# A change to a kernel

A Trainium2 kernel in raw Bass. Each change is traced through the code before it is run; then its result is given, and at the end why.

## The inputs

From the reference program:

~~~python
D_MODEL = 1024
BATCH = 1
SEQ = 256
DEPTH = 2
N_META = 16
EXPAND = 2
D_INNER = EXPAND * D_MODEL
BLOCK = 128
ROPE_THETA = 10000.0
EPS = 1e-6
NEG_INF = -1e30
MLA_HEADS = 8
MLA_Q_RANK = 384
MLA_KV_RANK = 256
MLA_NOPE = 128
MLA_ROPE = 64
MLA_QK = MLA_NOPE + MLA_ROPE
MLA_V = 128
MLA_WIDTH = MLA_HEADS * MLA_V
SWA_HEADS = 8
SWA_KV_HEADS = 2
SWA_REP = SWA_HEADS // SWA_KV_HEADS
SWA_HEAD_DIM = 128
SWA_WINDOW = 128
SWA_WIDTH = SWA_HEADS * SWA_HEAD_DIM
SWA_KV_WIDTH = SWA_KV_HEADS * SWA_HEAD_DIM
LRU_WIDTH = D_INNER
LRU_BLOCKS = 16
LRU_BLOCK_DIM = LRU_WIDTH // LRU_BLOCKS
LRU_C = 8.0
CONV_WIDTH = 4
CONV_PAD_LEFT = 2
CONV_PAD_RIGHT = 1
EVEN_SPLITS = (MLA_Q_RANK, MLA_KV_RANK, MLA_ROPE, SWA_WIDTH, SWA_KV_WIDTH, SWA_KV_WIDTH, D_INNER)
EVEN_IN = MLA_Q_RANK + MLA_KV_RANK + MLA_ROPE + SWA_WIDTH + 2 * SWA_KV_WIDTH + D_INNER
ODD_SPLITS = (LRU_WIDTH, D_INNER)
ODD_IN = LRU_WIDTH + D_INNER
N_EVEN = (DEPTH + 1) // 2
N_ODD = DEPTH // 2
CHUNK = 64
def setup_inputs(seed=0):
    out = dict(first_inputs(seed))
    for name, value in second_inputs(seed + 1).items():
        if name != "x":
            out[name + "_2"] = value
    return out
def setup_inputs(seed=0):
    import zlib
    import numpy as np
    out = dict(_drawn_inputs(seed))
    spreads = {}
    factors = {'norm_g': 7.154,
     'mla_g_q_lat': 8.0,
     'mla_g_kv_lat': 8.0,
     'mla_g_qn': 8.0,
     'mla_g_kn': 8.0,
     'swa_g_qn': 8.0,
     'swa_g_kn': 8.0,
     'swa_sink': 8.0,
     'lru_b_a': 64.0,
     'lru_b_x': 62.419,
     'lb_logits_2': 200.0,
     'hgrn_norm_2': 200.0,
     'lru_conv_b': 8.0,
     'ffn1_norm_2': 8.0,
     'ffn1_w_gate_2': 7.73,
     'ffn1_w_up_2': 7.203,
     'ffn1_w_down_2': 7.214,
     'mix_norm_2': 36.601,
     'pool_w_2': 5.001,
     'pool_scale_2': 51.553,
     'w_pool_proj_2': 4.983,
     'ffn2_norm_2': 8.0,
     'ffn2_w_gate_2': 7.696,
     'ffn2_w_up_2': 7.245,
     'ffn2_w_down_2': 7.247,
     'w_hgrn_proj_2': 3.05}
    for name, (base, spread) in spreads.items():
        noise = np.random.default_rng([zlib.crc32(name.encode()), seed]).standard_normal(out[name].shape)
        drawn = base * np.exp(spread * noise) if base else spread * noise
        out[name] = jnp.asarray(drawn.astype(out[name].dtype))
    for name, factor in factors.items():
        out[name] = (out[name] * factor).astype(out[name].dtype)
    return out
~~~

## The kernel

This version passes the check below. Parts that the changes do not touch are left out, as marked.

~~~python
from contextlib import ExitStack, contextmanager
import numpy as np
import concourse.bass as bass
from concourse import mybir
F32 = mybir.dt.float32
F32R = mybir.dt.float32r
U32 = mybir.dt.uint32
ALU = mybir.AluOpType
ACT = mybir.ActivationFunctionType
AX_X = mybir.AxisListType.X
P = 128
D = 1024
# ... lines 13 to 15 left out
T1 = N_META + SEQ
T2 = SEQ
EPS = 1e-6
# ... lines 19 to 96 left out
def odd_place(kind, n, q=0):
# ... lines 98 to 102 left out
NH = 8
# ... lines 104 to 118 left out
class Count:
    def __init__(self, eng, sem):
        self.eng, self.sem, self.base, self.k = eng, sem, 0, 0
    def up(self, ins):
        ins.then_inc(self.sem, 1)
        self.k += 1
    def wait(self):
        self.eng.wait_ge(self.sem, self.base + self.k)
    def step(self, ins):
        self.up(ins)
        self.wait()
# ... lines 130 to 138 left out
def program(nc, stream, x0, cols, rope, mats, band, levels, inv_count, out):
    slabs = stream.shape[0]
    ncols = cols.shape[1]
    with ExitStack() as ctx:
        def sb(name, shape, dt=F32):
            return ctx.enter_context(nc.sbuf_tensor(name, shape, dt))
        def sem(name):
            return ctx.enter_context(nc.semaphore(name))
        PS = ctx.enter_context(nc.psum_tensor("PS", [P, 8, 512], F32))
# ... lines 148 to 161 left out
        ones = sb("ones", [P, P])
        warm = sb("warm", [P, 2])
        lb = sb("lb", [P, 12, LAYERS, HEADS])
        sp = sb("sp", [P, 4, 32])
        rms = sb("rms", [P, 8])
        qscale = sb("qscale", [P, 2 * NH, 3])
# ... lines 168 to 173 left out
        work = sb("work", [P, 22464])
        taken = [0]
        def part(*dims):
            n = int(np.prod(dims))
            ap = work[:, taken[0]:taken[0] + n]
            taken[0] += n
            assert taken[0] <= work.shape[1], taken[0]
            if len(dims) == 2:
                return ap.rearrange("p (a b) -> p a b", a=dims[0])
            if len(dims) == 3:
                return ap.rearrange("p (a b c) -> p a b c", a=dims[0], b=dims[1])
            return ap
        QN, QR, KN, KR = part(NH, T1), part(4, T1), part(NH, T1), part(NH, T1)
        halves = part(2)
        QS, KS, G = part(NH, T1), part(2, T1), part(16, T1)
        PE_, SQPE, PER = part(T1), part(T1), part(T1)
        VM, VS = part(3, 1024), part(3, 256)
# ... lines 191 to 197 stand in the diff
        UR = zf[:, 6:8, :]
        ROT = [G[:, 12:14, :], G[:, 14:16, :]]
        zflat = zf[:, :, :].rearrange("p c t -> p (c t)")
        SB = [zflat[:, b * 3 * (T1 + 1):(b + 1) * 3 * (T1 + 1)].rearrange("p (a k) -> p a k", a=3) for b in range(2)]
        PT = [XG[:, :, :, :].rearrange("p a b t -> p (a b) t")[:, 0:3, :], TAB[:, 0:3, :]]
        maskR, identR = [hH[:, 0, :], hH[:, 1, :], hL[:, 0, :]], hL[:, 1, 0:P]
        MASK = work[:, at_xg + 3 * T1:at_xg + 6 * T1].rearrange("p (a t) -> p a t", a=3)
        taken[0] = 0
        XC = part(2, 4, T1)
        LA, LW, LI = part(2, 8, T1), part(2, 8, T1), part(2, 8, T1)
        GR, GS = part(2, 4, T2), part(4, T2)
        WL = part(WHOLE, SLAB)
        HS = zf[:, 0:2, :]
        taken[0] = 0
        lv = part(8, P)
        inv = part(4, T2)
        fz, Ee, Lg, Mx, Kt, Qt, Pf, Sf = (part(HD) for _ in range(8))
        Aa = part(2 * HEADS, P)
        Ab = Sf[:, 0:HEADS * P].rearrange("p (h s) -> p h s", s=P)
        V = Mx[:, :].rearrange("p (t n) -> p t n", t=2)
        og = part(HD)
        gt = part(16, T2)
        u, wa, wb = (part(4, POOL_PAD + T2) for _ in range(3))
        rsb, rsc = part(T2), part(2)
        nH, nL = YH[:, DC:2 * DC, :], YL[:, DC:2 * DC, :]
        dH, dL = YH[:, 0:4, 0:T2], YL[:, 0:4, 0:T2]
        pH, pL = YH[:, 4:8, 0:T2], YL[:, 4:8, 0:T2]
        M = fz
        landed = [sem(f"landed{i}") for i in range(RAW)]
        hi_ready, lo_ready, w_used = sem("hi_ready"), sem("lo_ready"), sem("w_used")
        x_loaded = [sem(f"x_loaded{j}") for j in range(4)]
        cols_loaded, ident_loaded, c_loaded, x_ready = sem("cols_loaded"), sem("ident_loaded"), sem("c_loaded"), sem("x_ready")
        consts, warm_ready, zeroed = sem("consts"), sem("warm_ready"), sem("zeroed")
        pair_ready = sem("pair_ready")
        sq_ready, ssq_ready, root_ready = sem("sq_ready"), sem("ssq_ready"), sem("root_ready")
        zf_ready, zhi_ready, zlo_ready = sem("zf_ready"), sem("zhi_ready"), sem("zlo_ready")
        sg_ready = sem("sg_ready")
        hf_ready, hhi_ready, hlo_ready = sem("hf_ready"), sem("hhi_ready"), sem("hlo_ready")
        dve_step, act_step, pool_step = sem("dve_step"), sem("act_step"), sem("pool_step")
        lb_d, lb_a = sem("lb_d"), sem("lb_a")
        tile_out, v_out = sem("tile_out"), sem("v_out")
        c2_loaded, u2_clear = sem("c2_loaded"), sem("u2_clear")
        job_out, m_loaded = sem("job_out"), sem("m_loaded")
# ... lines 241 to 247 stand in the diff
        sp_d, sp_a = sem("sp_d"), sem("sp_a")
        whole_landed, out_used = [sem(f"whole_landed{i}") for i in range(WHOLE)], sem("out_used")
        tap_done, xc_ready, lru_done, lru_out = sem("tap_done"), sem("xc_ready"), sem("lru_done"), sem("lru_out")
        gs_ready, gp_ready, li_ready, la_ready, tau_ready, sw_ready = sem("gs_ready"), sem("gp_ready"), sem("li_ready"), sem("la_ready"), sem("tau_ready"), sem("sw_ready")
        oy_ready = sem("oy_ready")
        fsig_ready, logsig_ready, mixf_ready = sem("fsig_ready"), sem("logsig_ready"), sem("mixf_ready")
        ksig_ready, ps_ready, ex_ready = sem("ksig_ready"), sem("ps_ready"), sem("ex_ready")
        m_ready, lv_done, a_ready = sem("m_ready"), sem("lv_done"), sem("a_ready")
        d_ready, dhi_ready, dlo_ready = sem("d_ready"), sem("dhi_ready"), sem("dlo_ready")
        phi_ready, plo_ready = sem("phi_ready"), sem("plo_ready")
        o_done, osq_ready, oss_done, odiag_ready, ospread_done, oms_ready, oroot_ready = sem("o_done"), sem("osq_ready"), sem("oss_done"), sem("odiag_ready"), sem("ospread_done"), sem("oms_ready"), sem("oroot_ready")
        hg_ready, ghi_ready, glo_ready = sem("hg_ready"), sem("ghi_ready"), sem("glo_ready")
        mf_ready, mhi_ready, mlo_ready = sem("mf_ready"), sem("mhi_ready"), sem("mlo_ready")
        sums_ready = sem("sums_ready")
        xhi_done, xlo_done, xsq_ready, xss_ready = sem("xhi_done"), sem("xlo_done"), sem("xsq_ready"), sem("xss_ready")
        xss_done, xroot_ready, rsb_ready = sem("xss_done"), sem("xroot_ready"), sem("rsb_ready")
        ga_ready, up_ready, f_out = sem("ga_ready"), sem("up_ready"), sem("f_out")
# ... lines 265 to 283 left out
        def odd(k):
            return Slab(0, 0).at(E_SLABS + k)
        def highs(s):
            return s.n + 1
        RING_SOURCE, WHOLE_SOURCE = odd_source()
        def ring(kind, n):
            return odd(RING_ORDER.index((kind, n)))
        def odd_bank(kind, n, q=0):
            return odd_place(kind, n, q)[0]
        J_KS, J_K, J_Q, J_V, J_VS, J_END = 6, 12, 24, 36, 42, 45
        J_QS = (8, 9, 10, 11, 20, 21, 22, 23)
        EVEN_SOURCE = even_source()
        UNITS = [("pe", 0), ("sk", 0), ("sq", 0), ("sq", 1), ("mk", 0), ("mk", 1), ("sq", 2), ("mk", 2), ("sq", 3)]
        UNITS += [("mq", 0), ("mk", 3), ("mq", 1), ("mq", 2), ("mq", 3)]
        UNIT_AT = (7, 9, 11, 13, 14, 16, 17, 18, 19, 21, 22, 23, 24, 25)
        KEYS = ("sk", "mk")
        def y_slot(n):
# ... lines 301 to 308 stand in the diff
            for j in range(4):
                sp.dma_start(X[:, 2 * j:2 * j + 2, :], x0[:, 2 * j:2 * j + 2, :]).then_inc(x_loaded[j], 16)
            sp.dma_start(raw[:, 0, :], stream[0]).then_inc(landed[0], 16)
            sp.dma_start(C[:], cols).then_inc(cols_loaded, 16)
            for s in range(1, RAW):
# ... lines 314 to 321 stand in the diff
            def load(n):
                sp.wait_ge(lo_ready, n - RAW + 1)
                if n < E_SLABS:
                    source = EVEN_SOURCE[n]
                elif n < E_SLABS + O_RING:
                    source = E_SLABS + RING_SOURCE[n - E_SLABS]
                else:
                    source = n + WHOLE_SLABS + (n >= second)
                sp.dma_start(raw[:, n % RAW, :], stream[source]).then_inc(landed[n % RAW], 16)
            def turns(a, b, behind):
                with sp.Fori(a, b) as turn:
                    for s in range(RAW):
                        sp.wait_ge(lo_ready, turn * RAW + s - RAW + 1)
                        sp.dma_start(raw[:, s, :], stream[turn * RAW + s + behind]).then_inc(landed[s], 16)
            for n in range(RAW, first * RAW):
                load(n)
            turns(first, second // RAW, WHOLE_SLABS)
# ... lines 339 to 343 left out
            for c in range(DC):
                sp.wait_ge(out_ready, c + 1)
                sp.dma_start(out[:, c, :], zf[:, c, 0:T2]).then_inc(stored, 16)
            sp.wait_ge(stored, 16 * DC)
        @block.gpsimd
        def _(pool):
            step = Count(pool, pool_step)
            pool.memset(ones[:], 1.0).then_inc(consts, 1)
            pool.memset(warm[:], 1.0).then_inc(warm_ready, 1)
            pool.memset(stat[:], 0.0).then_inc(consts, 1)
            pool.memset(qscale[:], 1.0).then_inc(consts, 1)
            pool.memset(halves, 0.0).then_inc(zeroed, 1)
            pool.memset(KR, 0.0).then_inc(zeroed, 1)
            pool.wait_ge(zeroed, 2)
            for a in range(2):
                pool.memset(halves[64 * a:64 * a + 64, a:a + 1], 1.0).then_inc(zeroed, 1)
            pool.memset(SQPE[64:128], 0.0).then_inc(zeroed, 1)
            pool.wait_ge(zeroed, 5)
            pool.memset(fixed[:, 0:1], EPS).then_inc(consts, 1)
            pool.wait_ge(uout_ready, len(UNITS))
# ... lines 364 to 376 left out
            step.up(pool.memset(wa[:], 0.0))
# ... lines 378 to 382 left out
            for lay in range(LAYERS):
# ... lines 384 to 388 left out
                for g in range(4):
                    w = (wa, wb)[g % 2]
                    step.up(pool.tensor_tensor(w[:, g, B0:], w[:, g, B0:], inv[:, g, :], ALU.mult))
                step.wait()
# ... lines 393 to 404 left out
        def _(act):
# ... lines 406 to 473 left out
            def mixer(lay, e):
# ... lines 475 to 483 left out
                def later(k, slab=True):
# ... lines 485 to 489 left out
                    elif k < M_OG:
                        last = act.activation(u[:, k - M_U, POOL_PAD:], at, ACT.Copy)
                    elif k < M_G:
# ... lines 493 to 516 left out
                for h in range(4):
                    step.up(act.activation(heads(Pf, h), heads(Lg, h), ACT.Abs, bias=lb[:, 10, lay, h:h + 1]))
                step.wait()
# ... lines 520 to 542 left out
                for j, m in enumerate(LEVELS):
# ... lines 544 to 581 left out
            def unit_squares(i):
                kind, j = UNITS[i]
                b, pair = i % 2, slice(2 * j, 2 * j + 2)
                act.wait_ge(job_out, {"pe": 6, "sk": J_KS + 2, "sq": J_QS[2 * j + 1] + 1, "mk": J_K + 2 * j + 2, "mq": J_Q + 2 * j + 6}[kind])
                if i >= 2:
                    act.wait_ge(uss_done, i - 1)
                turned = [k for k in range(i % 2, i, 2) if UNITS[k][0] != "mk"]
                if kind != "mk" and turned:
                    act.wait_ge(uout_ready, turned[-1] + 1)
                if kind == "pe":
                    act.activation(SQPE[0:64], PE_[0:64], ACT.Square)
                    last = act.activation(XG[:, b, 0, :], PE_[:], ACT.Copy, scale=C[:, C_KR:C_KR + 1])
                elif kind == "mk":
                    last = act.activation(usq[b][:, 0:2, :], KN[:, pair, :], ACT.Square)
                elif kind == "mq":
                    act.activation(usq[b][:, 0:2, :], QN[:, pair, :], ACT.Square)
                    act.activation(usq[b][:, 2, :], QR[:, j, :], ACT.Square)
                    last = act.activation(XG[:, b, 0, :], QR[:, j, :], ACT.Copy, scale=C[:, C_QR:C_QR + 1])
                else:
                    src, g = (KS[:, 0:2, :], C_SK) if kind == "sk" else (QS[:, pair, :], C_SQ)
# ... lines 602 to 607 stand in the diff
                    act.wait_ge(ums_ready, k + 1)
                    act.activation(UR, RT[:], ACT.Sqrt).then_inc(uroot_ready, 1)
            def even_layer():
                for i in range(5):
                    job(even(i), [(i, cf[:, i, :], P, T1)])
                act.wait_ge(job_out, 5)
                for c in range(5):
                    act.activation(csq[:, c, :], cf[:, c, :], ACT.Square).then_inc(csq_ready, 1)
                job(even(E_PE), [(5, PE_[:], P, T1)])
                act.wait_ge(css_done, 2)
                act.activation(RT[:, 0, :], PS[:, 0, 0:T1], ACT.Sqrt, bias=eps_col, scale=1.0 / 384)
                act.activation(RT[:, 1, :], PS[:, 1, 0:T1], ACT.Sqrt, bias=eps_col, scale=1.0 / 256).then_inc(croot_ready, 1)
                def units_at(p):
                    if p + 1 in UNIT_AT:
                        unit_squares(UNIT_AT.index(p + 1))
                    if p in UNIT_AT:
                        unit_root(UNIT_AT.index(p))
# ... lines 625 to 640 left out
                for i, q in enumerate(Q_ORDER):
                    job(even(E_Q + i), [(J_Q + 2 * i + a, QN[:, 2 * q + a, :] if q < 4 else QR[:, 2 * q + a - 8, :], P, T1) for a in range(2)])
                    units_at(E_Q + i)
                for i in range(2):
                    job(even(E_V + i), [(J_V + 3 * i + t, VM[0:m, t, 512 * i:512 * i + 512], m, 512) for t, (_, m) in enumerate(ROWS)])
                    units_at(E_V + i)
                split(even(E_VS + LEAD))
                act.wait_ge(qms_ready, 1)
                act.activation(qscale[:], qscale[:], ACT.Sqrt).then_inc(qroot_ready, 1)
                job(even(E_VS + 1), [(J_VS + t, VS[0:m, t, :], m, 256) for t, (_, m) in enumerate(ROWS)])
                act.preload_act_table_set("exp_and_others")
                def exps(n):
# ... lines 653 to 655 left out
                    for t, (_, m) in enumerate(ROWS):
                        act.wait_ge(nb_ready, 3 * n + t + 1)
                        act.activation(SB[b][0:m, t, 0:T1], PS[0:m, t, 0:T1], ACT.Exp, bias=stat[0:m, b, 1, t:t + 1],
                                       scale=qscale[0:m, n, t:t + 1], accum_out=stat[0:m, b, 2, t:t + 1]).then_inc(e_done, 1)
# ... lines 660 to 689 left out
                for k in range(16):
# ... lines 691 to 693 left out
                    if k == 1:
                        act.wait_ge(sp_d, 1)
                        act.activation(sp[:, 1], sp[:, 0], ACT.Exp, scale=-1.0).then_inc(sp_a, 1)
# ... lines 697 to 702 left out
            def odd_layer():
# ... lines 704 to 732 left out
                def decay(g, r):
                    k = 4 * g + r
                    act.wait_ge(lru_out, 4 * k + 4)
                    for d in range(2):
                        n = 16 * d + k
                        last = act.activation(LA[:, g % 2, 2 * r + d, :], LW[:, g % 2, 2 * r + d, :], ACT.Exp, scale=sp[:, 1, n:n + 1],
                                              bias=sp[:, 1, n:n + 1])
                    last.then_inc(la_ready, 1)
                def tau(g, r):
                    k = 4 * g + r
                    act.wait_ge(la_ready, k + 1)
                    for d in range(2):
                        n = 16 * d + k
                        lw = LW[:, g % 2, 2 * r + d, :]
                        last = act.activation(lw, lw, ACT.Tanh, scale=sp[:, 3, n:n + 1], bias=sp[:, 3, n:n + 1])
# ... lines 748 to 809 left out
        def _(dve):
# ... lines 811 to 840 left out
            def residual(n, s, scale, j):
                if j < 3:
                    dve.wait_ge(sums_ready, 3 * n + j + 1)
                elif s is None:
# ... lines 845 to 911 left out
            def mixer(lay, e, col):
# ... lines 913 to 941 left out
                for h in range(4):
                    step.up(dve.tensor_scalar(heads(Mx, h), heads(Lg, h), lb[:, 8, lay, h:h + 1], lb[:, 7, lay, h:h + 1],
                                              ALU.add, ALU.max))
                split(base.at(7 + LEAD))
                for h in range(4):
                    step.up(dve.scalar_tensor_tensor(heads(Sf, h), heads(Lg, h), lb[:, 8, lay, h:h + 1], heads(fz, h),
                                                     ALU.add, ALU.subtract))
                split(base.at(8 + LEAD))
                step.wait()
# ... lines 951 to 964 left out
                for j, m in enumerate(LEVELS):
# ... lines 966 to 971 left out
                    mask = lv[:, j:j + 1, :].to_broadcast([P, 8, P])
# ... lines 973 to 977 left out
                    if j < 7:
                        dve.wait_ge(ps_ready, lay * 8 + j + 1)
                        sl, _ = tree(Sf, m)
                        pl, pr = tree(Pf, m)
                        B = HD // (2 * m)
                        step.step(dve.tensor_tensor(sl, sl, pr[:, :, m - 1:m].to_broadcast([P, B, m]), ALU.add))
                        dve.tensor_tensor(pr, pr, pl[:, :, m - 1:m].to_broadcast([P, B, m]), ALU.add).then_inc(ps_ready, 1)
# ... lines 985 to 992 left out
                step.up(dve.scalar_tensor_tensor(og[:], Ee[:], 1.0, og[:], ALU.add, ALU.mult))
# ... lines 994 to 1000 left out
                step.wait()
                dve.wait_ge(osq_ready, lay + 1)
                step.up(dve.tensor_tensor(og[:], og[:], PS[:, 2:4, :].rearrange("p b t -> p (b t)"), ALU.mult))
                dve.wait_ge(oss_done, lay + 1)
                dve.tensor_scalar(rms[:], PS[:, 0, 0:8], 4.0 / P, 4.0 * EPS, ALU.mult, ALU.add).then_inc(oms_ready, 1)
# ... lines 1006 to 1008 left out
                dve.tensor_tensor(Lg[:, :].rearrange("p (n t) -> p n t", t=P), ident[:, None, :].to_broadcast([P, 8, P]),
                                  rms[:, :, None].to_broadcast([P, 8, P]), ALU.mult).then_inc(odiag_ready, 1)
# ... lines 1011 to 1032 left out
            def first_parts():
                dve.scalar_tensor_tensor(sp[:, 0], lam, -1.0, lam, ALU.mult, ALU.max).then_inc(sp_d, 1)
                step.up(dve.tensor_scalar(C[:, C_BA:C_BA + 64], C[:, C_BA:C_BA + 64], 0.5, None, ALU.mult))
                LB = C[:, C2 + LAYERS * C_LAYER + DC:C2 + LAYERS * C_LAYER + DC + 8].rearrange("p (l h) -> p l h", l=LAYERS)
                step.step(dve.tensor_tensor(lb[:, 11, 0], LB[:, 0], LB[:, 1], ALU.max))
                step.up(dve.tensor_tensor(lb[:, 0, 0], LB[:, 0], lb[:, 11, 0], ALU.subtract))
                dve.tensor_tensor(lb[:, 0, 1], LB[:, 1], lb[:, 11, 0], ALU.subtract).then_inc(lb_d, 1)
            def middle_parts():
                dve.wait_ge(sp_a, 1)
                step.step(dve.tensor_scalar(sp[:, 2], sp[:, 1], 2.0, None, ALU.add))
                step.step(dve.reciprocal(sp[:, 2], sp[:, 2]))
                step.step(dve.tensor_tensor(sp[:, 1], sp[:, 1], sp[:, 2], ALU.mult))
                step.step(dve.tensor_tensor(sp[:, 2], sp[:, 1], sp[:, 1], ALU.mult))
                step.step(dve.tensor_scalar(sp[:, 3], sp[:, 2], 1.0 / 17, None, ALU.mult))
                for odd_n in (15, 13, 11, 9, 7, 5, 3):
                    step.step(dve.scalar_tensor_tensor(sp[:, 3], sp[:, 3], 1.0 / odd_n, sp[:, 2], ALU.add, ALU.mult))
                step.step(dve.scalar_tensor_tensor(sp[:, 3], sp[:, 3], 1.0, sp[:, 1], ALU.add, ALU.mult))
                step.step(dve.tensor_scalar(sp[:, 3], sp[:, 3], 4.0, None, ALU.mult))
                step.step(dve.tensor_scalar(sp[:, 2], lam, -2.0, 0.0, ALU.mult, ALU.max))
                step.step(dve.tensor_tensor(sp[:, 3], sp[:, 3], sp[:, 2], ALU.add))
                step.up(dve.tensor_scalar(sp[:, 1], sp[:, 3], -2.0, None, ALU.mult))
# ... lines 1054 to 1056 left out
                step.up(dve.tensor_tensor(lb[:, 3, 0], lb[:, 1, 0], lb[:, 2, 1], ALU.mult))
                step.step(dve.tensor_tensor(lb[:, 3, 1], lb[:, 1, 1], lb[:, 2, 1], ALU.mult))
                step.step(dve.tensor_tensor(lb[:, 2, 0], lb[:, 3, 0], lb[:, 3, 1], ALU.add))
                step.up(dve.tensor_tensor(lb[:, 4, 0], lb[:, 3, 0], lb[:, 3, 0], ALU.subtract))
                step.step(dve.tensor_tensor(lb[:, 4, 1], lb[:, 2, 0], lb[:, 3, 0], ALU.subtract))
                step.step(dve.tensor_scalar(lb[:, 9], lb[:, 4], -1.0, 1.0, ALU.mult, ALU.add))
                step.up(dve.tensor_scalar(lb[:, 5], lb[:, 4], 1e-18, None, ALU.max))
                dve.tensor_scalar(lb[:, 6], lb[:, 9], 1e-18, None, ALU.max).then_inc(lb_d, 1)
                step.up(dve.tensor_scalar(lb[:, 2], lb[:, 4], 0.0, NEVER, ALU.is_le, ALU.mult))
                step.step(dve.tensor_scalar(lb[:, 3], lb[:, 9], 0.0, NEVER, ALU.is_le, ALU.mult))
            def last_parts():
                dve.wait_ge(lb_a, 3)
                step.up(dve.tensor_tensor(lb[:, 7], lb[:, 7], lb[:, 2], ALU.add))
                step.step(dve.tensor_tensor(lb[:, 8], lb[:, 8], lb[:, 3], ALU.add))
                step.step(dve.tensor_tensor(lb[:, 10], lb[:, 8], lb[:, 7], ALU.subtract))
            def even_layer():
                def c_scale():
                    dve.wait_ge(croot_ready, 1)
                    step.step(dve.reciprocal(RT[:], RT[:]))
                    for c in range(5):
                        dve.scalar_tensor_tensor(cf[:, c, :], cf[:, c, :], C[:, C_CN + c:C_CN + c + 1], RT[:, c // 3, :],
                                                 ALU.mult, ALU.mult).then_inc(cf_ready, 1)
                def unit(i):
# ... lines 1080 to 1104 stand in the diff
                def finish(i, inverted=False):
                    kind, j = UNITS[i]
                    b, pair = i % 2, slice(2 * j, 2 * j + 2)
                    if kind in KEYS and not inverted:
                        invert(i, 0)
                        invert(i, 1)
                    if kind == "mk":
                        step.wait()
                        dve.scalar_tensor_tensor(KN[:, pair, :], KN[:, pair, :], gain[:], UR, ALU.mult, ALU.mult)
                        dve.tensor_tensor(KR[0:64, 2 * j, :], PER[0:64, :], UR[0:64, 0, :], ALU.mult)
# ... lines 1115 to 1121 stand in the diff
                            last = dve.tensor_tensor(QS[:, pair, :], ROT[b], XG[:, b], ALU.add)
                        else:
                            step.step(dve.tensor_tensor(ROT[b], ROT[b], XG[:, b], ALU.add))
                            last = dve.tensor_tensor(KS[:], ROT[b], UR, ALU.mult)
                    last.then_inc(uout_ready, 1)
                def finish_at(p):
                    if p - 1 in UNIT_AT:
                        finish(UNIT_AT.index(p - 1))
                for i in range(E_KS):
                    split(even(i + LEAD))
# ... lines 1132 to 1138 stand in the diff
                    if i and p - 1 in UNIT_AT and UNITS[i - 1][0] == "mk":
                        invert(i - 1, 0)
                        unit(i)
                        invert(i - 1, 1)
                        finish(i - 1, True)
                        split(even(p + LEAD))
                    else:
                        finish_at(p)
                        split(even(p + LEAD))
                        if i is not None:
                            unit(i)
                    if p == E_KS + 2:
                        for c in range(5):
                            dve.wait_ge(chi_ready, c + 1)
                            dve.tensor_tensor(cL[:, c, :], cf[:, c, :], f32(cH[:, c, :]), ALU.subtract).then_inc(clo_ready, 1)
                finish_at(E_VS)
                split(even(E_VS + LEAD))
                dve.wait_ge(uout_ready, len(UNITS))
                step.up(dve.tensor_scalar(qscale[:, 0:NH], qscale[:, 0:NH], 1.0 / 192, EPS, ALU.mult, ALU.add))
                dve.tensor_scalar(qscale[:, NH:], qscale[:, NH:], 1.0 / 128, EPS, ALU.mult, ALU.add).then_inc(qms_ready, 1)
                split(even(E_VS + 1 + LEAD))
                dve.wait_ge(qroot_ready, 1)
                step.step(dve.reciprocal(qscale[:], qscale[:]))
                step.up(dve.tensor_scalar(nsink[:], C[:, C_SINK:C_SINK + NH], -1.0, None, ALU.mult))
                step.up(dve.tensor_scalar(qscale[:, 0:NH], qscale[:, 0:NH], QK_SCALE[0], None, ALU.mult))
                step.step(dve.tensor_scalar(qscale[:, NH:], qscale[:, NH:], QK_SCALE[1], None, ALU.mult))
                step.step(dve.tensor_scalar(nq[:], qscale[:, NH:], -1.0, None, ALU.mult))
                def shift(n):
                    b, kind, h = n % 2, n // NH, n % NH
                    for t, (_, m) in enumerate(ROWS):
# ... lines 1169 to 1174 left out
                        else:
                            last = dve.scalar_tensor_tensor(stat[0:m, b, 1, t:t + 1], top, -1.0, qscale[0:m, n, t:t + 1], ALU.mult, ALU.mult)
                        last.then_inc(nb_ready, 1)
                def normalize(n):
# ... lines 1179 to 1183 left out
                    step.up(dve.reciprocal(stat[0:96, b, 0, 0:2], stat[0:96, b, 2, 0:2]))
                    step.step(dve.reciprocal(stat[0:80, b, 0, 2:3], stat[0:80, b, 2, 2:3]))
                    for t, (_, m) in enumerate(ROWS):
# ... lines 1187 to 1224 left out
            def odd_layer():
                def conv(g, r, slab=True):
# ... lines 1227 to 1231 left out
                    for k, to, at in ((0, xc[:, 2:], u[:, 0:T1 - 2]), (1, xc[:, 1:], u[:, 0:T1 - 1]), (3, xc[:, 0:T1 - 1], u[:, 1:])):
                        w = C_CW + 16 * k + n
                        last = dve.scalar_tensor_tensor(to, at, C[:, w:w + 1], to, ALU.mult, ALU.add)
# ... lines 1235 to 1245 left out
                def driven(g, r):
# ... lines 1247 to 1249 left out
                    dve.scalar_tensor_tensor(li, li, 1.0, XC[:, g % 2, r:r + 1, :].to_broadcast([P, 2, T1]),
                                             ALU.add, ALU.mult).then_inc(li_ready, 1)
                def weighed(g, r):
# ... lines 1253 to 1256 left out
                    step.up(dve.tensor_tensor(li, li, lw, ALU.mult))
                def scans(g, r):
                    n, gb = 4 * g + r, g % 2
                    step.wait()
                    step.up(dve.tensor_tensor_scan(HS[:, 0, :], LA[:, gb, 2 * r, :], LI[:, gb, 2 * r, :], 0.0, ALU.mult, ALU.add))
# ... lines 1262 to 1308 left out
            dve.tensor_tensor(Lg[:, 0:T2].rearrange("p (n t) -> p n t", t=P), ident[:, None, :].to_broadcast([P, 2, P]),
                              rsc[:, :, None].to_broadcast([P, 2, P]), ALU.mult).then_inc(odiag_ready, 1)
# ... lines 1311 to 1316 left out
        def _(pe):
            def mm3(to, s, k, xh, xl, start, stop):
                wh, wl = w_hi[:, s.slot, k * P:(k + 1) * P], w_lo[:, s.slot, k * P:(k + 1) * P]
                pe.matmul(to, wh, xh, start=start, stop=False, skip_group_check=True)
                pe.matmul(to, wh, xl, start=False, stop=False, skip_group_check=True)
                return pe.matmul(to, wl, xh, start=False, stop=stop, skip_group_check=True)
            def norm(v, T):
# ... lines 1324 to 1326 left out
                for j in range(4):
                    pe.wait_ge(pair_ready, 4 * v + j + 1)
                    last = pe.matmul(PS[:, 6, 0:T], ones[:], zf[:, 2 * j, 0:T], start=j == 0, stop=j == 3)
                last.then_inc(ssq_ready, 1)
                fill(12 if v == 0 else 8)
            def fill(n):
                for _ in range(n):
                    pe.matmul(PS[:, 7, 0:T2], ones[:], ones[:, None, :].to_broadcast([P, 2, P]), start=True, stop=True, skip_group_check=True)
            def beside(slabs, banks, v):
                pe.wait_ge(lo_ready, slabs[-1].n + 1)
                pe.wait_ge(root_ready, v + 1)
                for k in range(DC):
                    pe.wait_ge(zlo_ready, v * DC + k + 1)
                    for s, to in zip(slabs, banks):
                        last = mm3(to, s, k, zH[:, k, :], zL[:, k, :], k == 0, k == DC - 1)
                        if k == DC - 1:
                            last.then_inc(w_used, 1)
            def from_z(s, to, T=T2, xo=0):
                pe.wait_ge(lo_ready, s.n + 1)
                for k in range(DC):
                    last = mm3(to, s, k, zH[:, k, xo:xo + T], zL[:, k, xo:xo + T], k == 0, k == DC - 1)
# ... lines 1348 to 1358 left out
            def half(b):
# ... lines 1360 to 1362 left out
                    pe.wait_ge(job_out, j - 3)
                return PS[0:rows, 4 + j % 4, 0:width]
            def rows3(to, x, k, m0, m, s, at, width, start, stop):
                xh, xl = x[0][:, k, m0:m0 + m], x[1][:, k, m0:m0 + m]
                wh, wl = w_hi[:, s.slot, at:at + width], w_lo[:, s.slot, at:at + width]
                pe.matmul(to, xh, wh, start=start, stop=False, skip_group_check=True)
                pe.matmul(to, xh, wl, start=False, stop=False, skip_group_check=True)
                return pe.matmul(to, xl, wh, start=False, stop=stop, skip_group_check=True)
            def even_layer():
                beside([even(i) for i in range(FIRST)], [job(i) for i in range(FIRST)], 0)
                for i in range(FIRST, 6):
                    from_z(even(i), job(i), T1)
                for c in range(5):
                    pe.wait_ge(csq_ready, c + 1)
                    last = pe.matmul(PS[:, c // 3, 0:T1], ones[:], csq[:, c, :], start=(c in (0, 3)), stop=(c in (2, 4)))
                    if c in (2, 4):
                        last.then_inc(css_done, 1)
# ... lines 1380 to 1407 stand in the diff
                        unit(UNIT_AT.index(p))
# ... lines 1409 to 1415 stand in the diff
                    from_z(even(e_qs(i)), job(J_QS[i]), T1)
                    units_at(e_qs(i))
                for i in range(4):
                    swa_query(i)
                pe.wait_ge(clo_ready, 5)
                for i in range(2):
                    s = even(E_K + i)
                    pe.wait_ge(lo_ready, s.n + 1)
                    for a in range(4):
                        to = job(J_K + 4 * i + a)
                        for k in range(2):
                            last = mm3(to, s, 2 * a + k, cH[:, 3 + k, :], cL[:, 3 + k, :], k == 0, k == 1)
                    last.then_inc(w_used, 1)
                    units_at(E_K + i)
                for i in range(4, 8):
                    swa_query(i)
                for i in range(6):
                    s = even(E_Q + i)
                    pe.wait_ge(lo_ready, s.n + 1)
                    for a in range(2):
                        to = job(J_Q + 2 * i + a)
                        for k in range(3):
                            last = mm3(to, s, 3 * a + k, cH[:, k, :], cL[:, k, :], k == 0, k == 2)
                    last.then_inc(w_used, 1)
                    units_at(E_Q + i)
                for i in range(2):
                    s = even(E_V + i)
                    pe.wait_ge(lo_ready, s.n + 1)
                    for t, (m0, m) in enumerate(ROWS):
                        to = job(J_V + 3 * i + t, m, 512)
                        for k in range(2):
                            last = rows3(to, (cH, cL), 3 + k, m0, m, s, k * 512, 512, k == 0, k == 1)
                    last.then_inc(w_used, 1)
                    units_at(E_V + i)
                for i in range(2):
                    s = even(E_VS + i)
                    pe.wait_ge(lo_ready, s.n + 1)
                    for t, (m0, m) in enumerate(ROWS):
                        to = job(J_VS + t, m, 256)
                        for c in range(4):
                            last = rows3(to, (zH, zL), 4 * i + c, m0, m, s, c * 256, 256, i == 0 and c == 0, i == 1 and c == 3)
                    last.then_inc(w_used, 1)
                pe.wait_ge(uout_ready, len(UNITS))
                pe.wait_ge(job_out, J_END)
                def scores(n):
# ... lines 1461 to 1463 left out
                    for t, (m0, m) in enumerate(ROWS):
                        if n:
                            pe.wait_ge(e_done, 3 * (n - 1) + t + 1)
                        to = PS[0:m, t, 0:T1]
                        if kind == 0:
                            pe.matmul(to, QN[:, h, m0:m0 + m], KN[:, h, :], start=True, stop=False)
                            last = pe.matmul(to, QR[:, h // 2, m0:m0 + m], KR[:, h, :], start=False, stop=True)
                        else:
                            pe.matmul(to, QS[:, h, m0:m0 + m], KS[:, h // 4, :], start=True, stop=False)
                            last = pe.matmul(to, identR[:, 0:m], maskR[t], start=False, stop=True)
                        last.then_inc(s_done, 1)
                def turned(n):
# ... lines 1476 to 1479 left out
                    for kt, (k0, km) in enumerate(ROWS):
                        for t, (m0, m) in enumerate(ROWS):
                            last = pe.transpose(PS[0:km, 3 + kt, m0:m0 + m], SB[b][0:m, t, k0:k0 + km], ident[0:m, 0:m])
                    last.then_inc(t_done, 1)
                def values(n):
# ... lines 1485 to 1488 left out
                    for kt, (k0, km) in enumerate(ROWS):
# ... lines 1490 to 1499 left out
                for k in range(16):
# ... lines 1501 to 1503 left out
                    for m in (0, 1, 2, 3, 4, 5, 7, 6) if k == 0 else range(DC):
                        if k == 0:
                            if m == 0:
                                pe.wait_ge(e_done, 3 * 2 * NH)
                            elif m == 3:
                                values(2 * NH - 1)
                            elif m == 7:
                                pe.wait_ge(gate_ready, 2 * NH)
                            elif m == 6:
# ... lines 1513 to 1517 left out
            def odd_layer():
                def tile(kind, n, q=0, width=T1):
                    bank, older = odd_place(kind, n, q)
                    if older:
# ... lines 1522 to 1524 left out
                        elif was == "gate":
# ... lines 1526 to 1565 left out
            def enter(base, e, banks, columns=False):
# ... lines 1567 to 1575 left out
                if columns:
                    for t in range(2):
                        pe.matmul(PS[:, 1, t:t + 1], zf[:, 0, t * P:(t + 1) * P], ones[:, 0:1], start=True, stop=True)
                pe.matmul(PS[:, 0, 0:T2], ones[:], zf[:, 0, 0:T2], start=True, stop=True).then_inc(xss_done, 1)
# ... lines 1580 to 1585 left out
            def ffn(base, f0, e):
# ... lines 1587 to 1592 left out
                down(base.at(ffn_d(0)), *half(0), True, False)
                with pe.Fori(0, FF // 2 - 1) as i:
                    for b in range(2):
# ... lines 1596 to 1600 left out
                        down(g.at(2), *half(1 - b), False, False)
                pe.wait_ge(hlo_ready, f0 + FF)
                down(base.at(FFN_SLABS - 1), *half(1), False, True)
            def mixer(lay, e):
                base = layer_slab(lay, K_MIX)
                def project(k, j, first=False):
# ... lines 1607 to 1609 left out
                    elif j >= 4:
# ... lines 1611 to 1644 left out
                for j, m in enumerate(LEVELS):
# ... lines 1646 to 1668 left out
                for h in range(HEADS):
                    to = PS[:, 2 + h // 2, (h % 2) * T2:(h % 2 + 1) * T2]
                    vh = V[:, :, h * P:(h + 1) * P]
                    pe.matmul(to[:, 0:P], vh[:, 0, :], Aa[:, 2 * h, :], start=True, stop=True, skip_group_check=True)
                    pe.matmul(to[:, P:2 * P], vh[:, 0, :], Ab[:, h, :], start=True, stop=False, skip_group_check=True)
                    last = pe.matmul(to[:, P:2 * P], vh[:, 1, :], Aa[:, 2 * h + 1, :], start=False, stop=True, skip_group_check=True)
# ... lines 1675 to 1677 left out
                for n in range(8):
                    last = pe.matmul(PS[:, 0, n:n + 1], Lg[:, n * P:(n + 1) * P], ones[:, 0:1], start=True, stop=True)
# ... lines 1680 to 1682 left out
                for b in range(2):
                    last = pe.matmul(PS[:, b, :], ones[:], Lg[:, b * 512:(b + 1) * 512], start=True, stop=True)
# ... lines 1685 to 1687 left out
                for m in range(DC + 1):
# ... lines 1689 to 1703 left out
                    if m:
                        pe.wait_ge(mlo_ready, lay * DC + m)
                        down(base.at(mix_o(m - 1)), *half(1 - b), m == 1, m == DC)
# ... lines 1707 to 1716 left out
            for c in range(DC):
                pe.wait_ge(xsq_ready, LAYERS * 12 + c // 2 + 1)
                for t in range(2):
                    last = pe.matmul(PS[:, 4, t:t + 1], zf[:, c, t * P:(t + 1) * P], ones[:, 0:1], start=(c == t == 0),
# ... lines 1721 to 1723 left out
            pe.matmul(PS[:, 5, 0:T2], ones[:], Lg[:, 0:T2], start=True, stop=True).then_inc(ospread_done, 1)
# ... lines 1725 to 1734 left out
def _filled(tiles):
    slab = np.zeros((P, 8, P), np.float32)
    for i, t in enumerate(tiles):
# ... lines 1738 to 1767 left out
def _ffn_slabs(gate, up, down):
    g, u, d = _tiles(gate), _tiles(up), _rows(down)
# ... lines 1770 to 1804 left out
def _constants():
    rope = np.zeros((P, 4, T1), np.float32)
    for i, dim in enumerate((64, 128)):
# ... lines 1808 to 1811 left out
    mats = np.zeros((P, 3, P), np.float32)
    i = np.arange(P)
    for c, dim in enumerate((64, 128)):
        first = i % dim < dim // 2
        mats[i[first] + dim // 2, c, i[first]] = -1.0
        mats[i[~first] - dim // 2, c, i[~first]] = 1.0
    mats[i, 2, i] = 1.0
# ... lines 1819 to 1822 left out
    for t, (m0, m) in enumerate(ROWS):
        band[0:m, t] = bias[m0:m0 + m]
# ... lines 1825 to 1827 left out
    for j, m in enumerate(LEVELS[:-1]):
# ... lines 1829 to 1831 left out
    return rope, mats, band, levels, np.ascontiguousarray(np.broadcast_to(inv[None], (P, 4, T2)))
def kernel(**inputs):
# ... lines 1834 to 1844 left out
    rope, mats, band, levels, inv_count = _constants()
    arrays = {"stream": np.stack(slabs), "x0": x0, "cols": _parameters(a), "rope": rope, "mats": mats, "band": band,
# ... lines 1847 to 1853 left out
~~~

## The check

Each version is built for the chip and then run in the instruction-level simulator with its race detector on. The run must end, and the outputs must be finite and agree with the reference within bounds. A version can fail by a data race, a semaphore race, a deadlock, NaN or inf, wrong values, a read of memory that it has not written, or a refusal by the build. The simulator fills memory that was never written with NaN and refuses most reads of bytes that still belong to an earlier tile.

## Change 1, to the kernel above

~~~diff
--- before.py
+++ after.py
@@ -191,7 +191,6 @@
         at_xg = taken[0]
         XG, RT = part(2, 2, T1), part(2, T1)
         TAB = part(4, T1)
-        swap64, swap128 = part(P), part(P)
         cf = G[:, 0:5, :]
         csq = zf
         usq = [zf[:, 3 * b:3 * b + 3, :] for b in range(2)]
@@ -241,7 +240,7 @@
         csq_ready, css_done, croot_ready = sem("csq_ready"), sem("css_done"), sem("croot_ready")
         cf_ready, chi_ready, clo_ready = sem("cf_ready"), sem("chi_ready"), sem("clo_ready")
         usq_ready, uss_done, ums_ready, uroot_ready, uout_ready = sem("usq_ready"), sem("uss_done"), sem("ums_ready"), sem("uroot_ready"), sem("uout_ready")
-        us_read, qms_ready, qroot_ready = sem("us_read"), sem("qms_ready"), sem("qroot_ready")
+        us_read, swapped, qms_ready, qroot_ready = sem("us_read"), sem("swapped"), sem("qms_ready"), sem("qroot_ready")
         ga_tanh, gate_ready, mr_ready, sink_done, s_done, nb_ready, e_done, p_ready = sem("ga_tanh"), sem("gate_ready"), sem("mr_ready"), sem("sink_done"), sem("s_done"), sem("nb_ready"), sem("e_done"), sem("p_ready")
         t_done, pt_ready, pv_done = sem("t_done"), sem("pt_ready"), sem("pv_done")
         y_ready, yhi_ready, ylo_ready = sem("y_ready"), sem("yhi_ready"), sem("ylo_ready")
@@ -301,8 +300,10 @@
             return (n + NH) % (2 * NH)
         def roots_before(i):
             return sum(kind in KEYS for kind, _ in UNITS[:i])
-        def turns_before(i):
-            return sum(kind != "mk" for kind, _ in UNITS[:i])
+        def reads_before(i):
+            return sum(kind not in KEYS for kind, _ in UNITS[:i])
+        def swaps_before(i):
+            return sum({"mk": 0, "pe": 4, "mq": 4, "sk": 2, "sq": 2}[kind] for kind, _ in UNITS[:i])
         block = ctx.enter_context(nc.Block())
         @block.sync
         def _(sp):
@@ -314,8 +315,6 @@
                 sp.dma_start(raw[:, s, :], stream[s]).then_inc(landed[s], 16)
             sp.dma_start(ident[:], mats[:, 2, :]).then_inc(ident_loaded, 16)
             sp.dma_start(TAB[:], rope).then_inc(c_loaded, 16)
-            for i, m in enumerate((swap64, swap128)):
-                sp.dma_start(m, mats[:, i, :]).then_inc(c_loaded, 16)
             first = -(-(E_SLABS + O_RING) // RAW)
             second = E_SLABS + O_RING + USED
             loads = second + USED + LEAD - 1
@@ -602,6 +601,14 @@
                     act.activation(usq[b][:, 0:2, :], src, ACT.Square)
                     last = act.activation(XG[:, b, :, :], src, ACT.Copy, scale=C[:, g:g + 1])
                 last.then_inc(usq_ready, 1)
+                if kind != "mk":
+                    act.wait_ge(usq_ready, i + 1)
+                    half = 32 if kind in ("pe", "mq") else 64
+                    heads_in = slice(0, 1) if half == 32 else slice(0, 2)
+                    for m0 in range(0, P, 2 * half):
+                        m1, m2 = m0 + half, m0 + 2 * half
+                        act.dma_start(ROT[b][m0:m1, heads_in, :], XG[m1:m2, b, heads_in, :]).then_inc(swapped, 16)
+                        act.dma_start(ROT[b][m1:m2, heads_in, :], XG[m0:m1, b, heads_in, :]).then_inc(swapped, 16)
             def unit_root(i):
                 if UNITS[i][0] in KEYS:
                     k = roots_before(i)
@@ -1080,25 +1087,29 @@
                     kind, j = UNITS[i]
                     b = i % 2
                     dve.wait_ge(uss_done, i + 1)
+                    a0 = 2 * b
                     if kind in KEYS:
                         if kind == "mk":
-                            dve.scalar_tensor_tensor(RT[:], PS[:, 0:2, 0:T1], 1.0 / 192, SQPE[:, None, :].to_broadcast([P, 2, T1]),
+                            dve.scalar_tensor_tensor(RT[:], PS[:, a0:a0 + 2, 0:T1], 1.0 / 192, SQPE[:, None, :].to_broadcast([P, 2, T1]),
                                                      ALU.mult, ALU.add).then_inc(ums_ready, 1)
                         else:
                             dve.wait_ge(cf_ready, 5)
-                            dve.tensor_scalar(RT[:], PS[:, 0:2, 0:T1], 1.0 / 128, EPS, ALU.mult, ALU.add).then_inc(ums_ready, 1)
+                            dve.tensor_scalar(RT[:], PS[:, a0:a0 + 2, 0:T1], 1.0 / 128, EPS, ALU.mult, ALU.add).then_inc(ums_ready, 1)
                     elif kind == "pe":
-                        step.step(dve.tensor_scalar(SQPE[:], PS[:, 0, 0:T1], 1.0 / 192, EPS, ALU.mult, ALU.add))
+                        dve.tensor_scalar(SQPE[:], PS[:, a0, 0:T1], 1.0 / 192, EPS, ALU.mult, ALU.add).then_inc(us_read, 1)
+                        dve.wait_ge(us_read, 1)
                     else:
                         n = 2 * j if kind == "mq" else NH + 2 * j
-                        dve.tensor_copy(qscale[0:96, n:n + 2, 0:2], PS[0:96, 0:2, 0:2])
-                        dve.tensor_copy(qscale[0:80, n:n + 2, 2:3], PS[0:80, 0:2, 2:3])
-                    if kind in ("pe", "mq"):
-                        dve.tensor_tensor(ROT[b][:, 0, :], PS[:, 2, 0:T1], TAB[:, 1, :], ALU.mult).then_inc(us_read, 1)
-                        step.up(dve.tensor_tensor(XG[:, b, 0, :], XG[:, b, 0, :], TAB[:, 0, :], ALU.mult))
-                    elif kind != "mk":
-                        dve.tensor_tensor(ROT[b], PS[:, 2:4, 0:T1], TAB[:, 3:4, :].to_broadcast([P, 2, T1]), ALU.mult).then_inc(us_read, 1)
-                        step.up(dve.tensor_tensor(XG[:, b], XG[:, b], TAB[:, 2:3, :].to_broadcast([P, 2, T1]), ALU.mult))
+                        dve.tensor_copy(qscale[0:96, n:n + 2, 0:2], PS[0:96, a0:a0 + 2, 0:2])
+                        dve.tensor_copy(qscale[0:80, n:n + 2, 2:3], PS[0:80, a0:a0 + 2, 2:3]).then_inc(us_read, 1)
+                    if kind != "mk":
+                        dve.wait_ge(swapped, 16 * swaps_before(i + 1))
+                        if kind in ("pe", "mq"):
+                            step.up(dve.tensor_tensor(ROT[b][:, 0, :], ROT[b][:, 0, :], TAB[:, 1, :], ALU.mult))
+                            step.up(dve.tensor_tensor(XG[:, b, 0, :], XG[:, b, 0, :], TAB[:, 0, :], ALU.mult))
+                        else:
+                            step.up(dve.tensor_tensor(ROT[b], ROT[b], TAB[:, 3:4, :].to_broadcast([P, 2, T1]), ALU.mult))
+                            step.up(dve.tensor_tensor(XG[:, b], XG[:, b], TAB[:, 2:3, :].to_broadcast([P, 2, T1]), ALU.mult))
                 def invert(i, a):
                     dve.wait_ge(uroot_ready, roots_before(i) + 1)
                     step.up(dve.reciprocal(UR[:, a, :], UR[:, a, :]))
@@ -1115,7 +1126,6 @@
                         last = dve.tensor_tensor(KR[64:128, 2 * j + 1, :], PER[64:128, :], UR[64:128, 1, :], ALU.mult)
                     else:
                         step.wait()
-                        dve.wait_ge(us_read, turns_before(i) + 1)
                         if kind in ("pe", "mq"):
                             last = dve.tensor_tensor(PER[:] if kind == "pe" else QR[:, j, :], ROT[b][:, 0, :], XG[:, b, 0, :], ALU.add)
                         elif kind == "sq":
@@ -1132,7 +1142,10 @@
                 step.up(dve.tensor_tensor(gain[:], C[:, C_QN:C_QN + 1], C[:, C_KN:C_KN + 1], ALU.mult))
                 split(even(E_KS + LEAD))
                 c_scale()
-                dve.wait_ge(c_loaded, 16 * 3)
+                dve.wait_ge(c_loaded, 16)
+                for part_of, m0, m1 in ((3, 0, 64), (1, 0, 32), (1, 64, 96)):
+                    step.up(dve.tensor_scalar(TAB[m0:m1, part_of, :], TAB[m0:m1, part_of, :], -1.0, None, ALU.mult))
+                step.wait()
                 dve.wait_ge(consts, 4)
                 for p in range(E_KS + 1, E_VS):
                     i = UNIT_AT.index(p) if p in UNIT_AT else None
@@ -1380,28 +1393,24 @@
                 def unit(i):
                     kind, j = UNITS[i]
                     b = i % 2
-                    if i and UNITS[i - 1][0] == "mk":
-                        pe.wait_ge(ums_ready, roots_before(i))
-                    elif i:
-                        pe.wait_ge(us_read, turns_before(i))
+                    a0 = 2 * b
+                    if i >= 2 and UNITS[i - 2][0] in KEYS:
+                        pe.wait_ge(ums_ready, roots_before(i - 1))
+                    elif i >= 2:
+                        pe.wait_ge(us_read, reads_before(i - 1))
                     pe.wait_ge(usq_ready, i + 1)
                     if kind in ("mq", "sq"):
                         for a in range(2):
                             for t, (m0, m) in enumerate(ROWS):
-                                to = PS[0:m, a, t:t + 1]
-                                pe.matmul(to, usq[b][:, a, m0:m0 + m], ones[:, 0:1], start=True, stop=(kind == "sq"))
+                                to = PS[0:m, a0 + a, t:t + 1]
+                                last = pe.matmul(to, usq[b][:, a, m0:m0 + m], ones[:, 0:1], start=True, stop=(kind == "sq"))
                                 if kind == "mq":
-                                    pe.matmul(to, usq[b][:, 2, m0:m0 + m], halves[:, a:a + 1], start=False, stop=True)
+                                    last = pe.matmul(to, usq[b][:, 2, m0:m0 + m], halves[:, a:a + 1], start=False, stop=True)
                     elif kind in KEYS:
                         for a in range(2):
-                            last = pe.matmul(PS[:, a, 0:T1], ones[:], usq[b][:, a, :], start=True, stop=True)
+                            last = pe.matmul(PS[:, a0 + a, 0:T1], ones[:], usq[b][:, a, :], start=True, stop=True)
                     else:
-                        pe.matmul(PS[:, 0, 0:T1], ones[:], SQPE[:], start=True, stop=True)
-                    if kind in ("pe", "mq"):
-                        last = pe.matmul(PS[:, 2, 0:T1], swap64, XG[:, b, 0, :], start=True, stop=True)
-                    elif kind != "mk":
-                        for a in range(2):
-                            last = pe.matmul(PS[:, 2 + a, 0:T1], swap128, XG[:, b, a, :], start=True, stop=True)
+                        last = pe.matmul(PS[:, a0, 0:T1], ones[:], SQPE[:], start=True, stop=True)
                     last.then_inc(uss_done, 1)
                 def units_at(p):
                     if p in UNIT_AT:
@@ -1409,7 +1418,6 @@
                 for i in range(2):
                     from_z(even(E_KS + i), job(J_KS + i), T1)
                     if i == 0:
-                        pe.wait_ge(c_loaded, 16 * 3)
                         pe.wait_ge(croot_ready, 1)
                     units_at(E_KS + i)
                 def swa_query(i):
~~~

### Trace

1. The diff, in order.
- `swap64`, `swap128` and their 256 columns of `work` go.
- Semaphore `swapped` is new.
- `turns_before` becomes `reads_before` and `swaps_before`, with 4 DMAs for pe/mq, 2 for sk/sq and 0 for mk.
- SP loads the two swap matrices no more, so `c_loaded` ends at 16.
- ACT, after `usq_ready`, issues DMAs XG to ROT with partition halves exchanged; each adds 16 to `swapped`.
- DVE `unit` reads banks `a0 = 2 * b` onward, moves `us_read`, waits on `swapped` and multiplies ROT in SBUF.
- `finish` loses its `us_read` wait.
- DVE waits `c_loaded` at 16 and negates parts of TAB.
- PE `unit` uses banks a0 and a0+1, waits for unit i-2, and drops the swap matmuls and its `c_loaded` wait.

2. Layout. `at_xg` comes before XG, RT and TAB, and the removed parts followed TAB. MASK is `at_xg + 3*T1` to `at_xg + 6*T1`, inside XG and RT as before. Nothing printed after TAB sits at a fixed offset. This closes.

3. Signs. `mats[i[first] + dim // 2, c, i[first]] = -1.0` makes output row i of a first half equal to -x[i+half]. For dim 128 that is rows 0 to 63; for dim 64, rows 0 to 31 and 64 to 95. The new negations are (3, 0, 64), (1, 0, 32), (1, 64, 96), the same rows. `half` is 32 or 64: for 32, m0 = 0 and 64 give four DMAs; for 64, m0 = 0 gives two. The counts match `swaps_before`. `step.wait()` follows the TAB writes, before `unit(0)`. The values agree.

4. Does ACT's DMA read XG before the activation has landed? `act.wait_ge(usq_ready, i + 1)` follows `last.then_inc(usq_ready, 1)`, and the last instruction is the one that writes XG. SQPE and usq are not read by the DMA. The order holds. Each DMA operand is in SBUF and takes its partitions from dim 0, which is legal.

5. Does the DMA overwrite ROT[b] while the old unit still reads it? Unit 3 (sq, b=1) has turned = [1] and waits `uout_ready` at 2; unit 6 (b=0) has turned = [0, 2] and waits at 3. Those counts come at the end of `finish`, after the reads. `uout_ready` is raised by DVE alone, unit after unit. Units 0 and 1 have no earlier user of ROT. Closed by that wait. XG is safe too: DVE multiplies it in place only after the wait on `swapped`, provided that wait really means its own DMAs.

6. PSUM. Unit 0 uses bank 0, unit 1 banks 2 and 3, unit 2 banks 0 and 1. PE for unit 2 (i-2 = pe) waits `us_read` at reads_before(1) = 1, which pe raises. Unit 3 (i-2 = sk) waits `ums_ready` at roots_before(2) = 1. Unit 6 (i-2 = mk, unit 4) waits roots_before(5) = 2, raised by sk and mk4. Unit 13 (i-2 = mq, unit 11) waits reads_before(12): units 0, 2, 3, 6, 8, 9, 11 make 7, and unit 11 raises the seventh. The second qscale copy carries the increment, and the Trainium skill describes the VectorE queue as strict FIFO. Jobs use banks 4 to 7, and `croot_ready` guards banks 0 and 1 after css. No bank conflict appears.

7. The removed `us_read` wait in `finish`: ROT is now written by a `step.up` instruction, and `step.wait()` in that branch covers both products. In the mk branch nothing depends on ROT. The pe case waits `us_read` at 1 before going on, so SQPE is complete. Closed.

8. Which DMAs can be in flight at a DVE wait on `swapped`? Unit 0 waits for 16*4 = 64; unit 1 for 96; unit 2 for 128. ACT runs `unit_squares(UNIT_AT.index(p + 1))` one step ahead: unit 0 at p=6, unit 1 at p=8. Can ACT issue unit 1's two DMAs before DVE passes unit 0's wait? For i=1 there is no `uss_done` wait and turned is empty. It needs `job_out` at 8, so PE and ACT must have done slab 7. DVE at p=7 does `split(even(p + LEAD))` first and `unit(0)` after it, so slab 8 is split before `unit(0)` whatever a LEAD of at least 1 is. PE passes its `unit(0)` on `usq_ready` alone. The printed lines hold nothing by which DVE's wait at 64 precedes unit 1's DMAs.

9. A later pair, in case the first is closed by a left-out line. Unit 2's squares at p=10 wait `uss_done` at 1 and `uout_ready` at 1 (unit 0). Does `unit_root(1)` at p=9 hold them back until DVE has passed unit 1's wait at 96? It waits `ums_ready`, which DVE raises in `unit(1)` before `dve.wait_ge(swapped, ...)`. So unit 2's 32 increments can arrive while DVE waits for 96. Unit 3 against unit 2 is alike: turned = [1] asks for `uout_ready` at 2 only. Units 11, 12 and 13 are adjacent mq units, where turned reaches only i-2. The same-parity guard leaves the neighbour open.

10. Would queue order rescue the count? All swaps are issued from ACT. The Trainium skill's DMA page (DMA: Bandwidth & Descriptors) says completion is not FIFO per issuing engine, that a DMA's 16 increments come from engines finishing independently, and that two DMAs in flight on one semaphore can satisfy a wait before the earlier data has landed. With unit 0 at 60 and unit 1 at 4, the sum is 64 and DVE reads ROT[0] with a part missing. The wait can be met by different increments. `landed` and `x_loaded` are one per slot; `c_loaded` was awaited only at its full total.

11. Deadlock: ACT issues the swaps of unit i before DVE needs them, and its extra wait is on its own engine's work. No cycle is seen.

12. Weighing: signs, banks, step counts and buffer reuse hold. What stands is the shared `swapped` semaphore, whose intermediate thresholds 64, 96 and 128 can be met by the next unit's DMAs. It would also leave ROT reads unordered, but the ambiguous wait itself comes first. The forecast is a semaphore race; the remaining doubt is the unprinted ACT and split lines and how strictly the detector treats DMAs of one queue.

Verdict before the run: it fails with a semaphore race (chance of passing: 24 in 100).

### Result

The version failed with a semaphore race.

~~~text
SemaphoreRace: Activation (I-558) increments semaphore 151:swapped from 64 to 80 and is not ordered after DVE (I-2862)'s wait for it >= 64, which can be met by Activation (I-530) (incremented it to 16), Activation (I-531) (incremented it to 32), Activation (I-532) (incremented it to 48), Activation (I-533) (incremented it to 64) and also by Activation (I-531) (incremented it to 32), Activation (I-532) (incremented it to 48), Activation (I-533) (incremented it to 64) and this update: on hardware the wait may pass after either.
~~~

## Trying a fix

Step 8 found this fault, and step 10 explains it. DVE's wait for `swapped` >= 64 counts unit 0's four DMAs, I-530 to I-533, while unit 1's first DMA, I-558, moves it from 64 to 80. A count per buffer parity is needed, because only same-parity units are ordered through `uout_ready`.

~~~diff
--- before.py
+++ after.py
@@ -241,5 +241,6 @@
         cf_ready, chi_ready, clo_ready = sem("cf_ready"), sem("chi_ready"), sem("clo_ready")
         usq_ready, uss_done, ums_ready, uroot_ready, uout_ready = sem("usq_ready"), sem("uss_done"), sem("ums_ready"), sem("uroot_ready"), sem("uout_ready")
-        us_read, swapped, qms_ready, qroot_ready = sem("us_read"), sem("swapped"), sem("qms_ready"), sem("qroot_ready")
+        us_read, qms_ready, qroot_ready = sem("us_read"), sem("qms_ready"), sem("qroot_ready")
+        swapped = [sem(f"swapped{i}") for i in range(2)]
         ga_tanh, gate_ready, mr_ready, sink_done, s_done, nb_ready, e_done, p_ready = sem("ga_tanh"), sem("gate_ready"), sem("mr_ready"), sem("sink_done"), sem("s_done"), sem("nb_ready"), sem("e_done"), sem("p_ready")
         t_done, pt_ready, pv_done = sem("t_done"), sem("pt_ready"), sem("pv_done")
@@ -303,6 +304,6 @@
         def reads_before(i):
             return sum(kind not in KEYS for kind, _ in UNITS[:i])
-        def swaps_before(i):
-            return sum({"mk": 0, "pe": 4, "mq": 4, "sk": 2, "sq": 2}[kind] for kind, _ in UNITS[:i])
+        def swaps_through(i):
+            return sum({"mk": 0, "pe": 4, "mq": 4, "sk": 2, "sq": 2}[kind] for kind, _ in UNITS[i % 2:i + 1:2])
         block = ctx.enter_context(nc.Block())
         @block.sync
@@ -608,6 +609,6 @@
                     for m0 in range(0, P, 2 * half):
                         m1, m2 = m0 + half, m0 + 2 * half
-                        act.dma_start(ROT[b][m0:m1, heads_in, :], XG[m1:m2, b, heads_in, :]).then_inc(swapped, 16)
-                        act.dma_start(ROT[b][m1:m2, heads_in, :], XG[m0:m1, b, heads_in, :]).then_inc(swapped, 16)
+                        act.dma_start(ROT[b][m0:m1, heads_in, :], XG[m1:m2, b, heads_in, :]).then_inc(swapped[b], 16)
+                        act.dma_start(ROT[b][m1:m2, heads_in, :], XG[m0:m1, b, heads_in, :]).then_inc(swapped[b], 16)
             def unit_root(i):
                 if UNITS[i][0] in KEYS:
@@ -1104,5 +1105,5 @@
                         dve.tensor_copy(qscale[0:80, n:n + 2, 2:3], PS[0:80, a0:a0 + 2, 2:3]).then_inc(us_read, 1)
                     if kind != "mk":
-                        dve.wait_ge(swapped, 16 * swaps_before(i + 1))
+                        dve.wait_ge(swapped[b], 16 * swaps_through(i))
                         if kind in ("pe", "mq"):
                             step.up(dve.tensor_tensor(ROT[b][:, 0, :], ROT[b][:, 0, :], TAB[:, 1, :], ALU.mult))
~~~

Each wait now asks for the full total issued so far on its parity. The next swap on that parity waits for the `uout_ready` of the last turned unit, which DVE raises after its `swapped[b]` wait, so it is ordered later. mk units add nothing. The totals are 224 on parity 0 and 256 on parity 1. One more semaphore is used. The remaining doubt is a data race that the first message hid, or a left-out line. Chance of passing: 82 in 100.

The patched version passed the check.

The pass confirms that a count per parity closes the `SemaphoreRace`, and shows no second fault; the patched version was not run on a chip. The patch cures the fault and gives up no part of the change. One phrase of the cause is too narrow: "only same-parity units are ordered through `uout_ready`". That count also covers older units of the other parity: unit 3's wait at 2 covers unit 0.

## Why change 1 failed

The rule is in the Trainium skill's page DMA: Bandwidth & Descriptors: two DMAs in flight on one semaphore can fill each other's count, and one issuing queue gives no order of completion. By that page a chip could multiply a `ROT[0]` that has not fully landed (not run). Before the change these lines had no such DMAs: the swap was a PE matmul into PSUM, and `uss_done` told DVE that it was complete.

The trace in hindsight. The forecast was right. Step 8 decided it, and step 10 supplied the DMA rule. One detail of step 9 is false: for "Units 11, 12 and 13" it says "turned reaches only i-2", but unit 10 is mk, so unit 12's last turned unit is 8; units 11 and 13 do reach 9 and 11. The conclusion there stands. The result settles the doubt in step 12 about how the detector treats DMAs of one queue: it objects. The left-out ACT and split lines did not order the pair. The unordered ROT reads named in step 12 share this cause, and the per-parity semaphores remove them in the patched version.

To carry over. When a kernel gains DMAs that several pipelined units count on one semaphore, check that each later unit's DMAs are issued only after the wait for the earlier total has passed, or only after the increments which that wait counts have all arrived. A buffer guard per parity holds a unit behind the last user of its own buffer and leaves the neighbouring unit open, so it protects a count kept per parity and not a shared one.
